# A change to a kernel

A Trainium2 kernel in raw Bass. Each change is traced through the code before it is run; then its result is given, and at the end why.

## The inputs

From the reference program:

~~~python
D_MODEL = 1024
BATCH = 1
SEQ = 512
DEPTH = 2
N_MIXERS = 2
N_ATTN_LAYERS = (DEPTH + 1) // 2
N_RWKV_LAYERS = DEPTH // 2
HEAD_DIM = 64
N_HEADS = D_MODEL // HEAD_DIM
N_META = 16
BLOCK = 128
D_FF = ((-(-8 * D_MODEL // 3)) + 255) // 256 * 256
DECAY_LORA = max(32, int(round(1.8 * D_MODEL ** 0.5 / 32)) * 32)
AAA_LORA = max(32, int(round(1.8 * D_MODEL ** 0.5 / 32)) * 32)
MV_LORA = max(32, int(round(1.3 * D_MODEL ** 0.5 / 32)) * 32)
GATE_LORA = max(32, int(round(0.6 * D_MODEL ** 0.8 / 32)) * 32)
RMS_EPS = 1e-6
GN_EPS = 64e-5
L2_EPS = 1e-12
kernel_name = 'hybrid_stickbreak_rwkv7_block'
_drawn_inputs = setup_inputs
def setup_inputs(seed: int = 0) -> dict:
    key = jax.random.key(seed)
    ks = jax.random.split(key, 32)
    D, H, N, F = D_MODEL, N_HEADS, HEAD_DIM, D_FF
    NA, NR = N_ATTN_LAYERS, N_RWKV_LAYERS
    def nrm(k, shape, scale):
        return jax.random.normal(k, shape, jnp.float32) * scale
    return {
        'x': nrm(ks[0], (BATCH, SEQ, D), 1.0),
        'meta_tokens': nrm(ks[1], (N_META, D), 1.0),
        'attn_norm': 1.0 + nrm(ks[2], (NA, D), 0.05),
        'w_qkv': nrm(ks[3], (NA, D, 3 * D), D ** -0.5),
        'w_o_attn': nrm(ks[4], (NA, D, D), D ** -0.5),
        'rwkv_norm': 1.0 + nrm(ks[5], (NR, D), 0.05),
        'rwkv_mu': jax.random.uniform(ks[6], (NR, 6, D), jnp.float32),
        'w_rkv': nrm(ks[7], (NR, 3, D, D), D ** -0.5),
        'w_o_rwkv': nrm(ks[8], (NR, D, D), D ** -0.5),
        'w0': jax.random.uniform(ks[9], (NR, D), jnp.float32, minval=-6.5, maxval=-1.5),
        'w1': nrm(ks[10], (NR, D, DECAY_LORA), D ** -0.5),
        'w2': nrm(ks[11], (NR, DECAY_LORA, D), DECAY_LORA ** -0.5),
        'a0': nrm(ks[12], (NR, D), 0.1),
        'a1': nrm(ks[13], (NR, D, AAA_LORA), D ** -0.5),
        'a2': nrm(ks[14], (NR, AAA_LORA, D), AAA_LORA ** -0.5),
        'v0': 1.0 + nrm(ks[15], (NR, D), 0.1),
        'v1': nrm(ks[16], (NR, D, MV_LORA), D ** -0.5),
        'v2': nrm(ks[17], (NR, MV_LORA, D), MV_LORA ** -0.5),
        'g1': nrm(ks[18], (NR, D, GATE_LORA), D ** -0.5),
        'g2': nrm(ks[19], (NR, GATE_LORA, D), GATE_LORA ** -0.5),
        'k_k': 0.85 + nrm(ks[20], (NR, D), 0.05),
        'k_a': 1.0 + nrm(ks[21], (NR, D), 0.05),
        'r_k': nrm(ks[22], (NR, H, N), 0.1),
        'ln_x_w': 1.0 + nrm(ks[23], (NR, D), 0.05),
        'ln_x_b': nrm(ks[24], (NR, D), 0.01),
        'ffn_norm': 1.0 + nrm(ks[25], (DEPTH, D), 0.05),
        'w_ffn_in': nrm(ks[26], (DEPTH, D, 2 * F), D ** -0.5),
        'w_ffn_out': nrm(ks[27], (DEPTH, F, D), F ** -0.5),
        'final_norm': 1.0 + nrm(ks[28], (D,), 0.05),
    }
def setup_inputs(seed=0):
    import zlib
    import numpy as np
    out = dict(_drawn_inputs(seed))
    spreads = {}
    factors = {'w1': 2.951,
     'w2': 2.902,
     'a0': 3.776,
     'v0': 72.452,
     'k_k': 2.712,
     'ln_x_w': 2.853,
     'ln_x_b': 8.0,
     'v1': 2.739,
     'v2': 2.753}
    for name, (base, spread) in spreads.items():
        noise = np.random.default_rng([zlib.crc32(name.encode()), seed]).standard_normal(out[name].shape)
        drawn = base * np.exp(spread * noise) if base else spread * noise
        out[name] = jnp.asarray(drawn.astype(out[name].dtype))
    for name, factor in factors.items():
        out[name] = (out[name] * factor).astype(out[name].dtype)
    return out
~~~

## The kernel

This version passes the check below. Parts that the changes do not touch are left out, as marked.

~~~python
import math
import concourse.bass as bass
from concourse import mybir
from concourse.alu_op_type import AluOpType as ALU
from contextlib import ExitStack
F32 = mybir.dt.float32
F32R = mybir.dt.float32r
ACT = mybir.ActivationFunctionType
ds = bass.ds
P = 128
D = 1024
T = 528
META = 16
SEQ = T - META
KT = D // P
# ... lines 16 to 26 left out
CHUNKS = -(-T // C)
TP = CHUNKS * C
PAD = TP - T
# ... lines 30 to 84 left out
def vcol(k, name, which=0):
# ... lines 86 to 88 left out
    rows, _, cols = src.shape
# ... lines 90 to 92 left out
def split_lo(k, j, kt):
    k.nc.vector.tensor_tensor(k.w_lo[j][:, 0:kt, :], k.raw[j][:, 0:kt, :],
                              k.w_hi[j][:, 0:kt, :].bitcast(F32), ALU.subtract).then_inc(k.lo_ready[j].h, 1)
# ... lines 96 to 99 left out
def gemm_sync(k, sp, g, nxt):
# ... lines 101 to 107 left out
    if nxt is not None:
# ... lines 109 to 129 left out
class Attention:
# ... lines 131 to 152 left out
        b.rows = area.tile("rows", [P, 2, P])
# ... lines 154 to 176 left out
    def wait_freed(self, eng, i):
        eng.wait_ge(self.k.psum_free[i % 2].h, i // 2 + 2)
# ... lines 179 to 198 left out
        for n, (name, which) in enumerate(VECTORS):
# ... lines 200 to 279 left out
    def vector(self, dve):
# ... lines 281 to 285 left out
        def low(m):
            dve.wait_ge(self.xh_r.h, m + 1)
            nc.vector.scalar_tensor_tensor(k.x_lo[:, m, :], k.res[:, m, :], gain(m), k.x_hi[:, m, :].bitcast(F32), ALU.mult,
                                           ALU.subtract).then_inc(self.xl_r.h, 1)
# ... lines 290 to 318 left out
        def rest_low(p, hp):
            n = 4 * p + 2 * hp + 1
            dve.wait_ge(self.rhi_r.h, n + 1)
            nc.vector.tensor_tensor(self.part(b.rest_lo[hp], 1), self.part(b.rest[hp], 1),
                                    self.part(b.rest_hi[hp], 1).bitcast(F32), ALU.subtract).then_inc(self.rlo_far.h, 1)
        def later_keys(p, hp):
# ... lines 325 to 327 left out
            for step, (to, width, skip) in enumerate(((2, 16, 128), (1, 144, 128), (0, 272, 128))):
# ... lines 329 to 331 left out
                nc.vector.tensor_tensor(own, own, b.rest[hp][:, at[to + 1]:at[to + 1] + width], ALU.add)\
                    .then_inc(self.add_r.h, 1)
        def sums_low(p, hp):
            dve.wait_ge(self.shi_r.h, 2 * p + hp + 1)
            nc.vector.tensor_tensor(b.sum_lo[hp][:], b.rest[hp][:, 512:SCORES], b.sum_hi[hp][:].bitcast(F32),
                                    ALU.subtract).then_inc(self.slo_r.h, 1)
# ... lines 338 to 358 left out
        for p in range(PAIRS):
# ... lines 360 to 389 left out
            nc.vector.tensor_tensor(b.o_lo[:, p, 0:META], k.psg[:, 1, 0:META], b.o_hi[:, p, 0:META].bitcast(F32), ALU.subtract)
            nc.vector.tensor_tensor(b.o_lo[:, p, META:T], k.psg[:, 0, :], b.o_hi[:, p, META:T].bitcast(F32),
                                    ALU.subtract).then_inc(self.olo_r.h, 1)
            if not last:
                evict(3 * p + 4, 1)
    def gpsimd(self, pool):
# ... lines 396 to 424 left out
        nc.gpsimd.tensor_tensor(b.acc[:], b.sq[0][:], b.sq[1][:], ALU.add).then_inc(self.acc_r.h, 2)
        for m in range(2, KT - 1):
            pool.wait_ge(self.sq_r.h, m + 1)
            pool.wait_ge(self.acc_r.h, m)
            nc.gpsimd.tensor_tensor(b.acc[:], b.acc[:], b.sq[m % 2][:], ALU.add).then_inc(self.acc_r.h, 1)
        for p in range(PAIRS):
            for hp in range(2):
                n = 4 * p + 2 * hp
                pool.wait_ge(self.rhi_r.h, n + 1)
                nc.gpsimd.tensor_tensor(self.part(b.rest_lo[hp], 0), self.part(b.rest[hp], 0),
                                        self.part(b.rest_hi[hp], 0).bitcast(F32), ALU.subtract).then_inc(self.rlo_near.h, 1)
# ... lines 436 to 616 left out
        out.append(Gemm(columns(w_in, (0, KT), lambda i, j, half=half: j * FT + half * FHALF + i), KT, FHALF,
                        fresh=fresh and half == 0))
# ... lines 619 to 633 left out
def unit_products(k, pe, u, rows, spans, x_hi, x_lo, first, last):
    j = u % 2
    for c, (at, size) in enumerate(spans):
# ... lines 637 to 644 left out
class Mlp:
    def __init__(self, k, n, wo, stages, nxt, first):
        self.k, self.n, self.nxt, self.tail, self.first = k, n, nxt, n == 1, first
        self.u0 = 2 * k.bodies
        self.spans = [(0, HALF), (HALF, HALF)] if n == 0 else [(META, SEQ)]
        self.t0 = self.spans[0][0]
        self.size = self.spans[0][1]
# ... lines 652 to 658 left out
        if nxt is not None:
# ... lines 660 to 669 left out
    def psum(self, j):
        return self.k.psg[:, 2 * j:2 * j + len(self.spans), 0:self.size]
# ... lines 672 to 679 left out
    def out_part(self, pe, i, t):
        for c in range(len(self.spans)):
# ... lines 682 to 684 left out
    def wait_done(self, eng, i):
        u = self.u0 + i
        eng.wait_ge(self.k.unit_done[u % 2].h, u // 2 + 1)
    def wait_freed(self, eng, i):
        u = self.u0 + i
        eng.wait_ge(self.k.psum_free[u % 2].h, u // 2 + 2)
# ... lines 691 to 710 left out
    def scalar(self, act, b):
# ... lines 712 to 721 left out
        nc.scalar.activation(self.cols(k.rstd), k.psx[:, 0:len(self.spans), 0:self.size], ACT.Ln, scale=1.0 / D,
# ... lines 723 to 743 left out
    def vector(self, dve, b):
        k, nc = self.k, self.k.nc
        def accumulate(m):
            dve.wait_ge(self.sq_r.h, m + 1)
            if m == 1:
                nc.vector.tensor_tensor(b.acc[:, self.t0:T], b.sq[0][:, self.t0:T], b.sq[1][:, self.t0:T],
                                        ALU.add).then_inc(self.acc_r.h, 2)
            elif m > 1:
                dve.wait_ge(self.acc_r.h, m)
                nc.vector.tensor_tensor(b.acc[:, self.t0:T], b.acc[:, self.t0:T], b.sq[m % 2][:, self.t0:T],
                                        ALU.add).then_inc(self.acc_r.h, 1)
        def accumulate_tail(m, c=0):
            cols = slice(self.t0, T) if self.tail else slice(c * HALF, c * HALF + HALF)
            dve.wait_ge(self.sq_r.h, KT * (1 + c) + m + 1)
            if m == 1:
                nc.vector.tensor_tensor(b.acc[:, cols], b.sq[0][:, cols], b.sq[1][:, cols], ALU.add).then_inc(self.acc_r.h, 2)
            elif m > 1:
                dve.wait_ge(self.acc_r.h, KT + (KT - 1) * c + m)
                nc.vector.tensor_tensor(b.acc[:, cols], b.acc[:, cols], b.sq[m % 2][:, cols], ALU.add).then_inc(self.acc_r.h, 1)
        def low(m):
            dve.wait_ge(self.xh_r.h, m + 1)
            nc.vector.scalar_tensor_tensor(b.x_lo[:, m, self.t0:T], k.res[:, m, self.t0:T], self.gain(m),
                                           b.x_hi[:, m, self.t0:T].bitcast(F32), ALU.mult,
                                           ALU.subtract).then_inc(self.xl_r.h, 1)
        def residual(i, m):
            self.wait_done(dve, i)
            if self.n == 0 and i == 0:
                row = k.res[:, m, :]
                nc.vector.tensor_tensor(row[:, 0:HALF], row[:, 0:HALF], self.bank(i, 0), ALU.add)
                nc.vector.tensor_tensor(row[:, HALF:T], row[:, HALF:T], self.bank(i, 1), ALU.add).then_inc(self.freed(i), 1)
                return
            if self.n == 0 and i == 1:
                row = self.cols(k.res[:, m, :])
                nc.vector.tensor_tensor(row, row, k.psx[:, 0:2, 0:HALF], ALU.add).then_inc(self.freed(i), 1)
                return
            row = self.cols(k.res[:, m, :])
            nc.vector.tensor_tensor(row, row, self.psum(i % 2), ALU.add).then_inc(self.freed(i), 1)
        def residual_half(i, m, c):
            self.wait_done(dve, i)
            row = k.res[:, m, c * HALF:c * HALF + HALF]
            nc.vector.tensor_tensor(row, row, self.bank(i, c), ALU.add).then_inc(self.freed(i), 1)
        def last_halves():
            first = self.nxt
            first.small_low(dve)
            beside = {1: 'N0 N1 M0 N2', 2: 'M1 L0 N3 M2', 3: 'L1 N4 M3 L2', 4: 'N5 M4 L3 N6', 5: 'M5 L4 N7 M6', 6: 'L5 M7 L6 L7'}
            for c in range(2):
                for m in range(KT):
# ... lines 791 to 794 left out
                    ops = beside.get(m, '').split() if c else []
# ... lines 796 to 816 left out
        for half in range(2):
            for r in range(FHALF):
# ... lines 819 to 839 left out
                if r == FHALF - 1:
                    dve.wait_ge(self.mh_r.h, c + 1)
                    nc.vector.tensor_tensor(b.mid_lo[:, r, self.t0:T], b.up[:, self.t0:T],
                                            b.mid_hi[:, r, self.t0:T].bitcast(F32), ALU.subtract).then_inc(self.ml_r.h, 1)
# ... lines 844 to 885 left out
    def next_norm(self, act, b):
        k, nc, first = self.k, self.k.nc, self.nxt
# ... lines 888 to 896 left out
        beside = {1: 'P0 P1 H0', 2: 'P2 H1 P3', 3: 'H2 P4 H3', 4: 'P5 H4 P6', 5: 'H5 P7', 6: 'H6 H7'}
        for c in range(2):
            for m in range(KT):
# ... lines 900 to 909 left out
                if c == 1:
                    for op in beside.get(m, '').split():
# ... lines 912 to 962 left out
    def gpsimd(self, pool, b):
# ... lines 964 to 969 left out
        for half in range(2):
            for r in range(FHALF - 1):
                c = half * FHALF + r
                pool.wait_ge(self.mh_r.h, c + 1)
                nc.gpsimd.tensor_tensor(b.mid_lo[:, r, self.t0:T], b.up[:, self.t0:T],
                                        b.mid_hi[:, r, self.t0:T].bitcast(F32), ALU.subtract).then_inc(self.ml_r.h, 1)
    def tensor(self, pe, b):
# ... lines 977 to 982 left out
        def products(i, rows, x_hi, x_lo, count, spans=None):
            return unit_products(k, pe, self.u0 + i, rows, spans or self.spans, x_hi, x_lo, 0, count - 1)
# ... lines 985 to 990 left out
        for half in range(2):
            for i in range(self.gate_unit(half, 0), self.out_unit(half, 0)):
                u = begin(i)
                if i == KT:
# ... lines 995 to 997 left out
                    for c in range(1, len(self.spans)):
# ... lines 999 to 1001 left out
                    for c in range(len(self.spans)):
# ... lines 1003 to 1005 left out
                    for c, (at, size) in enumerate(self.spans):
# ... lines 1007 to 1012 left out
            for m in range(2 * KT if halved else KT):
                i = self.out_unit(half, m)
                u = begin(i)
                spans = [m // KT] if halved else range(len(self.spans))
                if m == 0:
                    for c in spans:
# ... lines 1019 to 1023 left out
                    for c in spans:
                        done = self.part(pe, i, FHALF - 1, b.mid_hi, b.mid_lo, FHALF, c)
                else:
                    for c in spans:
# ... lines 1028 to 1037 left out
    def part(self, pe, i, t, x_hi, x_lo, count, c):
        k, (at, size) = self.k, self.spans[c]
# ... lines 1040 to 1046 left out
        k, first = self.k, self.first
# ... lines 1048 to 1082 left out
def mlp_first(k, att, wo, stages, nxt, r):
# ... lines 1084 to 1086 left out
    arr = 4 * KT * TP
    mids, rows = Area(k.nc, r.base + 4 * arr, r.put_base), Area(k.nc, r.base + 2 * arr, r.base + 3 * arr)
# ... lines 1089 to 1092 left out
def mlp_last(k, wo, stages, out, r):
# ... lines 1094 to 1096 left out
    row, arr, mid = 4 * T, 4 * KT * TP, 4 * FHALF * T
# ... lines 1098 to 1125 left out
    for n, (first, second, rank) in LORA.items():
# ... lines 1127 to 1131 left out
    for n, which in (('r', 0), ('k', 1), ('v_big', 2)):
# ... lines 1133 to 1135 left out
def real(t, m):
    return t[:, ds(m, 1), PAD:TP].rearrange("p o (a b) -> p (o a) b", a=2)
def row(t, m, cols=slice(None)):
    return t[:, ds(m, 1), cols].rearrange("p o t -> p (o t)")
def repeated(t, width):
    rows, parts, _ = t.shape
    return t[:, :, 0:width].rearrange("p t (o l) -> p t o l", o=1).broadcast_to([rows, parts, P // width, width])
# ... lines 1143 to 1156 left out
V2, W2, G1, A1, A2 = 2, 11, 14, 20, 22
V_UNITS = (0, 1, 3, 4, 5, 6, 7, 8)
# ... lines 1159 to 1161 left out
MIX_V, MIX_W, MIX_K, MIX_G, MIX_A, MIX_R = (KT * n for n in range(6))
class Front:
    def __init__(self, k, d, r, mus, lora, u0):
        self.k, self.d, self.r, self.u0 = k, d, r, u0
        mixed = [('v', 2), ('w', 3), ('k', 1), ('g', 5), ('a', 4), ('r', 0)]
        self.mu = [mus[n] for n, _ in mixed]
        self.omu = [which for _, which in mixed]
# ... lines 1169 to 1172 left out
        for second, name in ((V2, 'v'), (W2, 'w'), (A2, 'a')):
# ... lines 1174 to 1177 left out
        for units, name in ((V_UNITS, 'v_big'), (K_UNITS, 'k'), (R_UNITS, 'r')):
            for m, i in enumerate(units):
                self.srcs[i] = lora[name].src(m // 2, m % 2)
        (self.const_r, self.rs_r, self.pads_r, self.xn_r, self.part_r, self.mix_r, self.hi_r, self.even_r, self.odd_r,
         self.spilled, self.vf_in, self.hid_h, self.hid_l, self.turn_d, self.turn_r, self.v_step,
         self.sq_r, self.sums_d, self.spread_d, self.clip_r, self.root_r, self.norm_r, self.ka_r, self.kk_r, self.gh_hi,
         self.small_in, self.small_r, self.small_d) = (
            k.sem("f_" + n) for n in (
                "const", "rstd", "pads", "h", "part", "mixed", "x_hi", "lo_even", "lo_odd", "spilled", "v_first_in",
                "hid_hi", "hid_lo", "second", "second_read", "v_step", "k_sq", "k_sums", "spread", "clip", "root",
# ... lines 1188 to 1194 left out
    def small_low(self, dve):
        self.small_lo(dve, 0)
# ... lines 1197 to 1200 left out
    def small_lo(self, dve, n):
        r, width = self.r, self.widths[n]
        dve.wait_ge(self.small_r.h, 2 * n + 1)
        self.k.nc.vector.tensor_tensor(by_width(r.small_lo[n][:], width), repeated(r.small_raw[n], width),
                                       by_width(r.small_hi[n][:].bitcast(F32), width), ALU.subtract).then_inc(self.small_r.h, 1)
# ... lines 1206 to 1209 left out
    def dest(self, n):
# ... lines 1211 to 1214 left out
        return r.b_hi[:, m, :], low[:, m, PAD:TP]
    def wait_done(self, eng, i):
        u = self.u0 + i
        eng.wait_ge(self.k.unit_done[u % 2].h, u // 2 + 1)
    def wait_freed(self, eng, i):
        u = self.u0 + i
        eng.wait_ge(self.k.psum_free[u % 2].h, u // 2 + 2)
# ... lines 1222 to 1225 left out
    def spans(self, n):
        return [(META, SEQ)] if n >= MIX_R else [(0, HALF), (HALF, HALF)]
    def wait_low(self, eng, n):
        eng.wait_ge((self.odd_r if n % 2 else self.even_r).h, KT // 2 + n // 2 + 1)
    def wait_low_half(self, eng, m, c):
        eng.wait_ge((self.odd_r if m % 2 else self.even_r).h, c * KT // 2 + m // 2 + 1)
# ... lines 1232 to 1245 left out
    def mix_half(self, dve, m, c):
# ... lines 1247 to 1250 left out
        self.k.nc.vector.scalar_tensor_tensor(tmp, self.r.xn[:, m, self.cols(c)], self.mu[0](m), tmp, ALU.mult,
                                              ALU.add).then_inc(self.mix_r.h, 1)
# ... lines 1253 to 1256 left out
    def low_half(self, dve, m, c):
        hi, lo = self.dest(m)
        dve.wait_ge(self.hi_r.h, KT * c + m + 1)
        self.k.nc.vector.tensor_tensor(lo[:, self.cols(c)], self.r.tmp[m][:, self.cols(c)], hi[:, self.cols(c)].bitcast(F32),
                                       ALU.subtract).then_inc((self.odd_r if m % 2 else self.even_r).h, 1)
    def weights_hi(self, act, i):
        if i in (V2, W2, A2):
            act.wait_ge(self.small_in.h, 16 * {V2: 5, W2: 6, A2: 7}[i])
        if i in self.narrow:
            k, j, u, width = self.k, (self.u0 + i) % 2, self.u0 + i, self.narrow[i]
            act.wait_ge(k.raw_loaded[j].h, 16 * (u // 2 + 1))
            act.wait_ge(k.unit_done[j].h, u // 2)
            k.nc.scalar.activation(by_width(k.w_hi[j][:, 0:KT, :], width), repeated(k.raw[j][:, 0:KT, :], width), ACT.Copy)\
                .then_inc(k.hi_ready[j].h, 1)
            return
        unit_hi(self.k, act, self.u0 + i, KT)
    def weights_lo(self, dve, i):
        k, j = self.k, (self.u0 + i) % 2
        if i == V2:
            dve.wait_ge(k.hi_ready[j].h, (self.u0 + i) // 2 + 1)
            k.nc.vector.tensor_tensor(k.w_hi[j][C:P, 0:KT, :], k.raw[j][C:P, 0:KT, :],
                                      k.w_hi[j][C:P, 0:KT, :].bitcast(F32), ALU.subtract).then_inc(k.lo_ready[j].h, 1)
            return
        if i in self.narrow:
            width = self.narrow[i]
            dve.wait_ge(k.hi_ready[j].h, (self.u0 + i) // 2 + 1)
            k.nc.vector.tensor_tensor(by_width(k.w_lo[j][:, 0:KT, :], width), repeated(k.raw[j][:, 0:KT, :], width),
                                      by_width(k.w_hi[j][:, 0:KT, :].bitcast(F32), width), ALU.subtract)\
                .then_inc(k.lo_ready[j].h, 1)
            return
        unit_lo(k, dve, self.u0 + i, KT)
    def part(self, act, n):
        m = n % KT
        self.wait_low(act, n - AHEAD)
        self.k.nc.scalar.activation(self.r.tmp[n % AHEAD][:], self.r.xn[:, m, 1:T + 1], ACT.Copy,
                                    scale=self.r.omu[:, self.omu[n // KT], m:m + 1]).then_inc(self.part_r.h, 1)
    def mix(self, dve, n):
        m, tmp = n % KT, self.r.tmp[n % AHEAD]
        dve.wait_ge(self.part_r.h, KT + n + 1)
        self.k.nc.vector.scalar_tensor_tensor(tmp[:], self.r.xn[:, m, 0:T], self.mu[n // KT](m), tmp[:], ALU.mult,
                                              ALU.add).then_inc(self.mix_r.h, 1)
    def high(self, act, n):
        if n == MIX_W:
            act.wait_ge(self.spilled.h, 16)
        if n == MIX_G:
            act.wait_ge(self.small_d.h, 2)
        if n in (MIX_K, MIX_A, MIX_R):
            self.wait_done(act, {MIX_K: V_UNITS[-1], MIX_A: G1 + 1, MIX_R: K_UNITS[-1]}[n])
        act.wait_ge(self.mix_r.h, KT + n + 1)
# ... lines 1306 to 1311 stand in the diff
    def sync(self, sp):
        k, r = self.k, self.r
        for i in range(2, FRONT_UNITS):
            unit_load(k, sp, self.u0 + i, self.srcs[i], KT)
            if i in (V2, W2, A2):
                rank = self.srcs[i].shape[0]
                for at in range(rank, P, rank):
                    sp.dma_start(k.raw[(self.u0 + i) % 2][at:at + rank, 0:KT, :], self.srcs[i]).then_inc(self.small_in.h, 16)
            if i == 3:
                sp.wait_ge(self.rs_r.h, 2)
                sp.dma_start(r.kk_in[:, :, PAD:TP], k.v_first).then_inc(self.vf_in.h, 16)
                sp.dma_start(k.res_kept, k.res[:]).then_inc(self.spilled.h, 16)
    def scalar(self, act):
        k, r, nc = self.k, self.r, self.k.nc
        def second(which, out, bias):
            for m in range(KT):
                if m < KT - 1:
                    act.wait_ge(self.turn_d.h, (KT - 1) * which + m + 1)
                else:
                    self.wait_done(act, (V2, W2, A2)[which])
                nc.scalar.activation(real(out, m), k.psx[:, 2 * (m % 2):2 * (m % 2) + 2, 0:HALF], ACT.Sigmoid,
                                     bias=bias(m)).then_inc(self.turn_r.h, 1)
        def evict(out, units, m):
            self.wait_done(act, units[m])
            nc.scalar.activation(real(out, m), halves(k, (self.u0 + units[m]) % 2), ACT.Copy)\
# ... lines 1337 to 1345 left out
        def v_copy(m):
            self.wait_done(act, V_UNITS[m])
            nc.scalar.activation(real(r.vv, m), halves(k, (self.u0 + V_UNITS[m]) % 2), ACT.Copy)\
                .then_inc(self.freed(V_UNITS[m]), 1)
        def r_evict(m):
            i = R_UNITS[m]
            self.wait_done(act, i)
            nc.scalar.activation(r.rr[:, m, C:TP], k.psg[:, 2 * ((self.u0 + i) % 2), :], ACT.Copy)\
# ... lines 1354 to 1358 left out
        def k_evict(m):
            act.wait_ge(self.v_step.h, 3 * m + 3)
            evict(r.kk_in, K_UNITS, m)
        def square(m):
            if m >= 2:
                act.wait_ge(self.sums_d.h, m - 1)
            self.wait_freed(act, K_UNITS[m] if m else W2)
            nc.scalar.activation(r.sq[m % 2][:].rearrange("p (a b) -> p a b", a=2), real(r.kk_in, m), ACT.Square,
                                 scale=vcol(k, 'k_k')(m)).then_inc(self.sq_r.h, 1)
        def key_scale(m):
            if m >= 2:
                act.wait_ge(self.kk_r.h, 2 * (m - 1))
            act.wait_ge(self.turn_r.h, 2 * KT + m + 1)
            nc.scalar.activation(r.ka[m % 2], r.aa[:, m, PAD:TP], ACT.Identity, scale=vcol(k, 'k_a')(m),
                                 bias=r.omka[:, m:m + 1]).then_inc(self.ka_r.h, 1)
        def parts(first, last):
            for n in range(first, last + 1):
                self.part(act, n)
        def highs(first, last):
            for n in range(first, last + 1):
                self.high(act, n)
        self.part_half(act, 0, 1)
        self.part_half(act, 1, 1)
        for m in range(KT):
            self.high_half(act, m, 1)
            if m + 2 < KT:
                self.part_half(act, m + 2, 1)
        nc.scalar.preload_act_table_set("sigmoid_and_others")
        hidden_v()
# ... lines 1388 to 1423 stand in the diff
        k_evict(0)
        parts(24, 27)
        self.weights_hi(act, 12)
        k_evict(1)
        second(1, r.gs, vcol(k, 'w0'))
        self.weights_hi(act, 13)
        square(0)
        highs(24, 27)
        parts(28, 29)
        self.weights_hi(act, 14)
        k_evict(2)
        parts(30, 31)
        highs(28, 31)
        self.weights_hi(act, 15)
        k_evict(3)
        square(1)
        self.weights_hi(act, 16)
        gate_hidden(0)
        square(2)
        parts(32, 35)
        self.weights_hi(act, 17)
        gate_hidden(1)
        square(3)
        highs(32, 35)
        self.weights_hi(act, 18)
        k_evict(4)
        square(4)
        parts(36, 39)
        self.weights_hi(act, 19)
        k_evict(5)
        square(5)
        highs(36, 39)
        self.weights_hi(act, 20)
        k_evict(6)
        square(6)
        parts(40, 47)
        self.weights_hi(act, 21)
        highs(40, 43)
        k_evict(7)
        highs(44, 47)
        square(7)
        hidden_a()
        self.weights_hi(act, 22)
        self.weights_hi(act, 23)
        r_evict(0)
        second(2, r.aa, vcol(k, 'a0'))
        self.weights_hi(act, 24)
# ... lines 1471 to 1474 left out
        self.weights_hi(act, 25)
# ... lines 1476 to 1479 left out
        self.weights_hi(act, 26)
        r_evict(2)
        key_scale(2)
        key_scale(3)
        self.weights_hi(act, 27)
        r_evict(3)
        key_scale(4)
        key_scale(5)
        self.weights_hi(act, 28)
        r_evict(4)
        key_scale(6)
        key_scale(7)
        self.weights_hi(act, 29)
        nc.scalar.preload_act_table_set("natural_log_exp_and_others")
        act.wait_ge(self.norm_r.h, 2)
        nc.scalar.activation(r.ch.w_ext[:, :, 1:C + 1], r.gs[:, :, 0:C], ACT.Exp, scale=DECAY)
        nc.scalar.activation(r.ch.w_inv[:], r.gs[:, :, 0:C], ACT.Exp, scale=-DECAY).then_inc(r.ch.exps.h, 1)
        r_evict(5)
        r_evict(6)
        r_evict(7)
    def vector(self, dve):
        k, r, nc = self.k, self.r, self.k.nc
        def mixed(*ns):
            for n in ns:
                self.mix(dve, n)
        def lowered(*ns):
# ... lines 1506 to 1520 stand in the diff
                part = r.hid_s[at:at + rank, :].rearrange("p (a b) -> p a b", a=2)
                last = nc.vector.tensor_tensor(part, ps[at:at + rank], part.bitcast(F32), ALU.subtract)
            last.then_inc(done, 1)
        def key_unit(m):
            dve.wait_ge(self.spread_d.h, m + 1)
            nc.vector.scalar_tensor_tensor(real(r.xn, m), real(r.kk_in, m), vcol(k, 'k_k')(m),
                                           k.psx[:, 2 * (m % 2):2 * (m % 2) + 2, 0:HALF], ALU.mult,
                                           ALU.mult).then_inc(self.kk_r.h, 1)
            dve.wait_ge(self.ka_r.h, m + 1)
            nc.vector.tensor_tensor(real(r.kk_in, m), real(r.kk_in, m), r.ka[m % 2].rearrange("p (a b) -> p a b", a=2),
                                    ALU.mult).then_inc(self.kk_r.h, 1)
        def running(m):
            if m == 0:
                dve.wait_ge(self.turn_r.h, 2 * KT)
            done = nc.vector.tensor_tensor_scan(r.gs[:, m, :], r.reset[:], r.gs[:, m, :], 0.0, ALU.mult, ALU.add)
            if m == KT - 1:
                done.then_inc(self.norm_r.h, 1)
        self.normalize_half(dve, 0, 1)
        self.normalize_half(dve, 1, 1)
        self.mix_half(dve, 0, 1)
        for m in range(2, KT):
            self.normalize_half(dve, m, 1)
            self.mix_half(dve, m - 1, 1)
            self.low_half(dve, m - 2, 1)
        self.mix_half(dve, KT - 1, 1)
        self.low_half(dve, KT - 2, 1)
# ... lines 1547 to 1582 stand in the diff
        self.weights_lo(dve, 11)
        mixed(24, 25, 26, 27)
        self.weights_lo(dve, 12)
        self.weights_lo(dve, 13)
        lowered(24, 26)
        mixed(28, 29)
        self.weights_lo(dve, 14)
        mixed(30, 31)
        lowered(28, 30)
        self.weights_lo(dve, 15)
        dve.wait_ge(self.pads_r.h, 5)
        running(0)
        running(1)
        self.weights_lo(dve, 16)
        mixed(32, 33, 34, 35)
        self.weights_lo(dve, 17)
        lowered(32, 34)
        running(2)
        self.weights_lo(dve, 18)
        mixed(36, 37, 38, 39)
        self.weights_lo(dve, 19)
        lowered(36, 38)
        running(3)
        self.weights_lo(dve, 20)
        mixed(*range(40, 48))
        self.weights_lo(dve, 21)
        lowered(40, 42, 44, 46)
# ... lines 1610 to 1625 left out
        nc.vector.tensor_tensor(r.ghid_lo, r.ghid[:, 0, :], r.ghid_hi[:, 0, :].bitcast(F32), ALU.subtract)
        for at in (G_REST, 3 * G_REST):
            part = slice(at, at + G_REST)
            nc.vector.tensor_tensor(r.ghid_hi[part, 1, :], r.ghid[part, 1, :], r.ghid_hi[part, 1, :].bitcast(F32), ALU.subtract)
# ... lines 1630 to 1640 left out
        nc.vector.memset(r.ch.w_ext[:, :, 0:1], 1.0).then_inc(self.v_step.h, 1)
        dve.wait_ge(self.v_step.h, 3 * KT + 1)
# ... lines 1643 to 1646 left out
    def gpsimd(self, pool):
# ... lines 1648 to 1650 left out
        nc.gpsimd.tensor_scalar(r.omu[:], k.vec[:, at:at + 6, :], -1.0, 1.0, ALU.mult, ALU.add).then_inc(self.const_r.h, 1)
        nc.gpsimd.tensor_scalar(r.omka[:], k.vec[:, n, :], -1.0, 1.0, ALU.mult, ALU.add)
        nc.gpsimd.memset(r.heads[:], 0.0).then_inc(k.pads.h, 1)
        pool.wait_ge(k.pads.h, 1)
        nc.gpsimd.memset(r.heads[0:HD, 0:HD], 1.0)
        nc.gpsimd.memset(r.heads[HD:P, HD:P], 1.0).then_inc(k.pads.h, 1)
        pool.wait_ge(k.pads.h, 2)
        nc.gpsimd.memset(r.pick[:], 1.0).then_inc(k.pads.h, 1)
        nc.gpsimd.memset(r.put[:], 1.0).then_inc(k.pads.h, 1)
        pool.wait_ge(k.pads.h, 4)
        nc.gpsimd.affine_select(out=r.pick[:], in_=r.pick[:], compare_op=ALU.is_ge, fill=0.0, base=0,
                                pattern=[[2 * HD, KT], [-HD, H]], channel_multiplier=1).then_inc(k.pads.h, 1)
        nc.gpsimd.affine_select(out=r.put[:], in_=r.put[:], compare_op=ALU.is_ge, fill=0.0, base=0,
                                pattern=[[2 * HD, KT], [1, P]], channel_multiplier=-HD).then_inc(k.pads.h, 1)
        pool.wait_ge(k.pads.h, 6)
        nc.gpsimd.affine_select(out=r.pick[:], in_=r.pick[:], compare_op=ALU.is_ge, fill=0.0, base=HD - 1,
                                pattern=[[-2 * HD, KT], [HD, H]], channel_multiplier=-1).then_inc(k.pads.h, 1)
        nc.gpsimd.affine_select(out=r.put[:], in_=r.put[:], compare_op=ALU.is_ge, fill=0.0, base=HD - 1,
                                pattern=[[-2 * HD, KT], [-1, P]], channel_multiplier=HD).then_inc(k.pads.h, 1)
        pool.wait_ge(k.pads.h, 8)
        chunk_masks(k, r.ch, pool)
        pool.wait_ge(self.rs_r.h, 1)
        nc.gpsimd.memset(r.xn[:, :, 0:1], 0.0).then_inc(self.pads_r.h, 1)
        pool.wait_ge(self.rs_r.h, 2)
        nc.gpsimd.memset(r.reset[:], 1.0).then_inc(k.pads.h, 1)
        pool.wait_ge(k.pads.h, 9)
        nc.gpsimd.memset(r.reset[:].rearrange("p (c t) -> p c t", t=C)[:, :, 0:1], 0.0)
        for t in (r.aa, r.vv, r.kk_in, r.gs):
# ... lines 1679 to 1684 stand in the diff
            pool.wait_ge(self.kk_r.h, 2 * m + 1)
            pool.wait_ge(self.ka_r.h, m + 1)
            done = nc.gpsimd.tensor_tensor(r.aa[:, m, PAD:TP], r.aa[:, m, PAD:TP], r.xn[:, m, PAD:TP], ALU.mult)
        done.then_inc(k.pads.h, 1)
        pool.wait_ge(k.pads.h, 10)
        pool.wait_ge(r.ch.exps.h, 1)
        pool.wait_ge(self.sums_d.h, KT)
        pool.wait_ge(self.kk_r.h, 2 * KT)
        nc.gpsimd.tensor_tensor(r.ch.bk[:, :, 0, :], r.aa[:, :, 0:C], r.ch.w_inv[:], ALU.mult)
        nc.gpsimd.tensor_tensor(r.ch.bk[:, :, 1, :], r.kk_in[:, :, 0:C], r.ch.w_inv[:], ALU.mult)
    def tensor(self, pe, second_sums):
        k, r, nc = self.k, self.r, self.k.nc
        def begin(i):
            u = self.u0 + i
# ... lines 1699 to 1711 stand in the diff
            begin(i)
            for c in range(len(self.spans(first))):
                for t in range(KT):
                    row_products(i, first + t, c)
        def unit_by_rows(i, first):
            begin(i)
            for t in range(KT):
                self.wait_low(pe, first + t)
                for c in range(len(self.spans(first))):
                    row_products(i, first + t, c)
        def second_begin(i):
            u = self.u0 + i
            pe.wait_ge(k.lo_ready[u % 2].h, u // 2 + 1)
            pe.sem_inc(k.psum_free[u % 2].h, 1)
        def second_row(i, which, m):
            j = (self.u0 + i) % 2
            s = KT * which + m
            if s >= 2:
                pe.wait_ge(self.turn_r.h, s - 1)
            for half in range(2):
                cols = slice(half * HALF, half * HALF + HALF)
                parts = (k.w_hi[j],) if i == V2 else (k.w_hi[j], k.w_lo[j])
                for w in parts:
                    done = nc.tensor.matmul(k.psx[:, 2 * (m % 2) + half, 0:HALF], w[:, m, :], r.hid_s[:, cols],
# ... lines 1736 to 1752 stand in the diff
            w_hi, w_lo = r.small_hi[which], r.small_lo[which]
            for a, (w, x) in enumerate(((w_hi, hi), (w_hi, lo), (w_lo, hi))):
                done = nc.tensor.matmul(k.psx[:, 2 + c, 0:HALF], w[:, t, :], x[:, at:at + size],
                                        start=t == 0 and a == 0, stop=t == KT - 1 and a == 2)
            if t == KT - 1 and c == 1:
                done.then_inc(self.small_d.h, 1)
        def head_sums(*ms):
            for m in ms:
                pe.wait_ge(self.sq_r.h, m + 1)
                if m == 0:
                    pe.wait_ge(self.turn_r.h, 2 * KT)
                for half in range(2):
                    done = nc.tensor.matmul(k.psx[0:H, half, 0:HALF], r.pick[:, m, :],
                                            r.sq[m % 2][:, half * HALF:(half + 1) * HALF], start=m == 0, stop=m == KT - 1)
                done.then_inc(self.sums_d.h, 1)
        def spread(*ms):
            for m in ms:
                if m == 0:
                    pe.wait_ge(self.turn_r.h, 3 * KT)
                    pe.wait_ge(self.norm_r.h, 1)
                elif m >= 2:
                    pe.wait_ge(self.kk_r.h, 2 * m - 3)
                for half in range(2):
                    done = nc.tensor.matmul(k.psx[:, 2 * (m % 2) + half, 0:HALF], r.put[:, m, :],
                                            r.n16[:, half * HALF:(half + 1) * HALF], start=True, stop=True)
# ... lines 1778 to 1784 left out
        for i in V_UNITS[0:2]:
            begin(i)
            for t in range(KT):
                row_products(i, t, 0)
        for t in range(KT):
            self.wait_low_half(pe, t, 1)
            small_row(0, t, 1)
            row_products(V_UNITS[0], t, 1)
        for t in range(KT):
            row_products(V_UNITS[1], t, 1)
        pe.wait_ge(self.hid_l.h, 1)
        unit_beside(V_UNITS[2], MIX_V, V2, 0)
        for i in V_UNITS[3:]:
            unit(i, MIX_V)
        pe.wait_ge(self.turn_r.h, KT)
# ... lines 1800 to 1810 left out
        unit_by_rows(G1, MIX_G)
        unit(G1 + 1, MIX_G)
# ... lines 1813 to 1838 left out
def chunk_masks(k, ch, pool):
# ... lines 1840 to 1842 left out
    for t, value in fills:
        nc.gpsimd.memset(t[:], value).then_inc(ch.mk.h, 1)
# ... lines 1845 to 1847 left out
        rows = slice(C * hp, C * hp + C)
# ... lines 1849 to 1870 left out
def chunk_stage(k, r, g2, wo):
    nc = k.nc
    with ExitStack() as tmp:
# ... lines 1874 to 1923 left out
        def steps(eng, step):
# ... lines 1925 to 1930 left out
        with nc.Block() as block:
# ... lines 1932 to 1943 left out
            def _(act):
# ... lines 1945 to 1947 left out
                def copy_v(n):
                    nc.scalar.activation(vc[:, :, 1, :], chunk(r.vv, n), ACT.Copy).then_inc(vc_r.h, 1)
# ... lines 1950 to 2008 left out
            def _(pool):
                def products(n):
# ... lines 2011 to 2014 left out
                    nc.gpsimd.tensor_tensor(bk[:, :, 1, :], chunk(r.kk_in, n), ch.w_inv[:], ALU.mult).then_inc(bk_r.h, 1)
# ... lines 2016 to 2020 left out
                nc.gpsimd.tensor_tensor(r.center, r.center, k.ident[:], ALU.add)
# ... lines 2022 to 2026 left out
            def _(dve):
                def products(n, p):
# ... lines 2029 to 2032 left out
                    else:
                        nc.vector.tensor_tensor(ar[p][:, :, 0, :], chunk(r.xn, n), ch.w_ext[:, :, 0:C], ALU.mult)
                        nc.vector.tensor_tensor(ar[p][:, :, 1, :], chunk(r.rr, n), ch.w_ext[:, :, 1:C + 1],
# ... lines 2036 to 2038 left out
                def first_xt(n, p):
# ... lines 2040 to 2044 left out
                    nc.vector.tensor_tensor(odd, odd, eye_cols(1), ALU.add).then_inc(xt_r.h, 1)
                def first_xs(n):
# ... lines 2047 to 2050 left out
                    nc.vector.tensor_tensor(even, even, eye_cols(0), ALU.add).then_inc(xs_r.h, 1)
# ... lines 2052 to 2057 left out
                def next_xt(n, p, e):
                    dve.wait_ge(dx_d.h, level_count(n, e))
                    if e == levels - 1:
                        for rows in (slice(0, HC), slice(C, C + HC)):
                            part = xt[p][rows, :, HC:C]
                            last = nc.vector.tensor_tensor(part, part, dt_ps[rows, :, :], ALU.subtract)
                        last.then_inc(xt_r.h, 1)
                    else:
                        w = 2 ** (e + 1)
                        part = block_cols_of_pairs(xt[p][:], w, 1)
                        nc.vector.tensor_tensor(part, part, dt_ps.rearrange("p m (g w) -> p m g w", w=w),
                                                ALU.subtract).then_inc(xt_r.h, 1)
                def next_xs(n, e):
                    w = 2 ** (e + 1)
                    if e == levels - 2:
                        nc.vector.tensor_tensor(xs[:, :, 0:w], xs[:, :, 0:w], dx_ps[:, :, 0:w], ALU.subtract)\
                            .then_inc(xs_r.h, 1)
                    elif e < levels_of(n) - 1:
                        part = block_cols_of_pairs(xs[:], w, 0)
                        nc.vector.tensor_tensor(part, part, dx_ps.rearrange("p m (g w) -> p m g w", w=w),
                                                ALU.subtract).then_inc(xs_r.h, 1)
# ... lines 2079 to 2095 left out
                def step(c, q, chain, prep, ahead):
                    n, p = c + 1, 1 - q
                    if c == 0:
                        dve.wait_ge(g_split.h, 1)
                        nc.vector.tensor_tensor(r.g_lo[:], r.g_raw[:, 0], r.g_hi[:, 0].bitcast(F32), ALU.subtract)
                        nc.vector.tensor_tensor(r.g_hi[C:P, 1], r.g_raw[C:P, 1], r.g_hi[C:P, 1].bitcast(F32),
                                                ALU.subtract).then_inc(g_split.h, 1)
# ... lines 2103 to 2106 left out
                    if chain:
                        dve.wait_ge(av_r.h, c + 1)
                        if c:
                            dve.wait_ge(w_d.h, c)
                            nc.vector.scalar_tensor_tensor(wt[:], wy_ps, -1.0, av[q][:], ALU.mult, ALU.subtract)\
# ... lines 2112 to 2137 left out
                    if chain and prep:
                        dve.wait_ge(s_d.h, c + 1)
                        nc.vector.tensor_tensor(ch.state[:], ch.state[:], s_ps, ALU.add).then_inc(s_step.h, 1)
# ... lines 2141 to 2152 left out
            def _(pe):
# ... lines 2154 to 2191 left out
                def quads(n, p, half, parts=(0, 1)):
                    if half == 0 and parts[0] == 0:
                        pe.wait_ge(uvv_r.h, n + 1)
                    elif half == 1 and parts[0] == 0:
                        pe.wait_ge(arm_r.h, 2 * n + 1)
                    first = half * KT + parts[0] * KT // 2
                    size = P if n else C
                    for h, m, rows in heads[first:first + len(parts) * KT // 2]:
# ... lines 2200 to 2202 left out
                    if parts[-1] == 1:
# ... lines 2204 to 2211 left out
                def times_x(n, p, e, beside=None):
# ... lines 2213 to 2218 left out
                    for m in range(KT):
                        if beside is not None:
                            for h, _, rows in heads[2 * m:2 * m + 2]:
                                beside(m, rows)
# ... lines 2223 to 2351 left out
def rwkv_arrays(k):
# ... lines 2353 to 2362 left out
    r.gs, r.aa, r.rr, r.xn, r.vv, r.kk_in = (area.tile(n, [P, KT, TP]) for n in ("gs", "aa", "rr", "xn", "vv", "kk_in"))
    r.free = area.at
    first = Area(k.nc, r.free, SBUF_END)
# ... lines 2366 to 2369 left out
    r.tmp = [r.aa[:, q, PAD:TP] for q in range(AHEAD)]
    r.hid = area.tile("hid", [P, T])
    r.reset = area.tile("reset", [P, TP])
# ... lines 2373 to 2387 left out
    r.small_lo = [k.nc.alloc_sbuf_tensor_at(f"{n}1_lo", [P, KT, P], F32R, offset=at)
# ... lines 2389 to 2395 left out
    r.b_lo = [k.nc.alloc_sbuf_tensor_at(f"x_b_lo{n}", [P, KT, TP], F32R, offset=r.base + 2 * n * 4 * KT * TP) for n in range(2)]
    rows = k.res[:].rearrange("p a b -> p (a b)")
# ... lines 2398 to 2402 left out
class Output:
    def __init__(self, k, r):
# ... lines 2405 to 2410 left out
        self.late = slice(C, TP)
# ... lines 2412 to 2436 left out
    def vector(self, dve):
        k, r, nc = self.k, self.r, self.k.nc
        lnw, lnb, rk = vcol(k, 'ln_x_w'), vcol(k, 'ln_x_b'), vcol(k, 'r_k')
        def product(m):
            if m >= 2:
                dve.wait_ge(self.sums_d.h, m - 1)
            nc.vector.scalar_tensor_tensor(self.prod[m % 2], r.rr[:, m, self.late], rk(m), r.kk_in[:, m, self.late], ALU.mult,
                                           ALU.mult).then_inc(self.prod_r.h, 1)
        def finish(m):
# ... lines 2446 to 2450 left out
            nc.vector.scalar_tensor_tensor(self.u[q], self.u[q], lnb(m), self.bon[q], ALU.add, ALU.add)\
# ... lines 2452 to 2456 left out
        def low(m):
            dve.wait_ge(self.xh_r.h, m + 1)
            nc.vector.tensor_tensor(k.x_lo[:, m, META:T], self.fin[m % 2], k.x_hi[:, m, META:T].bitcast(F32), ALU.subtract)\
# ... lines 2460 to 2462 left out
        for m in range(KT):
            q = m % 2
            dve.wait_ge(self.sums_d.h, m + 1)
            nc.vector.tensor_tensor(self.bon[q], self.bonus[q], r.vv[:, m, self.late], ALU.mult).then_inc(self.bon_r.h, 1)
# ... lines 2467 to 2528 left out
~~~

## The check

Each version is built for the chip and then run in the instruction-level simulator with its race detector on. The run must end, and the outputs must be finite and agree with the reference within bounds. A version can fail by a data race, a semaphore race, a deadlock, NaN or inf, wrong values, a read of memory that it has not written, or a refusal by the build. The simulator fills memory that was never written with NaN and refuses most reads of bytes that still belong to an earlier tile.

## Change 1, to the kernel above

~~~diff
--- before.py
+++ after.py
@@ -1306,6 +1306,8 @@
         self.k.nc.scalar.activation(self.dest(n)[0], self.r.tmp[n % AHEAD][:], ACT.Copy).then_inc(self.hi_r.h, 1)
     def low(self, eng, n):
         hi, lo = self.dest(n)
+        if n // KT == MIX_G // KT:
+            eng.wait_ge(self.v_step.h, 3 * (n % KT) + 2)
         eng.wait_ge(self.hi_r.h, KT + n + 1)
         eng.tensor_tensor(lo, self.r.tmp[n % AHEAD][:], hi.bitcast(F32), ALU.subtract)\
             .then_inc((self.odd_r if n % 2 else self.even_r).h, 1)
@@ -1388,36 +1390,35 @@
         v_copy(0)
         self.weights_hi(act, 2)
         parts(8, 9)
+        self.weights_hi(act, 3)
         v_copy(1)
-        self.weights_hi(act, 3)
-        parts(10, 11)
         second(0, r.rr, vcol(k, 'v0'))
         self.weights_hi(act, 4)
+        parts(10, 11)
         highs(8, 11)
         parts(12, 13)
+        self.weights_hi(act, 5)
         v_copy(2)
-        self.weights_hi(act, 5)
         self.small_hi(1)
         parts(14, 15)
         highs(12, 13)
+        self.weights_hi(act, 6)
         v_copy(3)
-        self.weights_hi(act, 6)
         highs(14, 15)
         parts(16, 18)
+        self.weights_hi(act, 7)
         v_copy(4)
-        self.weights_hi(act, 7)
         parts(19, 21)
+        self.weights_hi(act, 8)
         v_copy(5)
-        self.weights_hi(act, 8)
         parts(22, 23)
+        self.weights_hi(act, 9)
         v_copy(6)
-        self.weights_hi(act, 9)
-        highs(16, 19)
+        self.weights_hi(act, 10)
+        v_copy(7)
+        highs(16, 23)
         act.wait_ge(self.small_d.h, 2)
         nc.scalar.activation(r.hid[:].rearrange("p (a b) -> p a b", a=2), self.small_ps(), ACT.Tanh).then_inc(self.hid_h.h, 1)
-        v_copy(7)
-        self.weights_hi(act, 10)
-        highs(20, 23)
         act.wait_ge(self.hid_h.h, 2)
         nc.scalar.activation(r.hid_s[:], r.hid[:], ACT.Copy).then_inc(self.hid_h.h, 1)
         self.weights_hi(act, 11)
@@ -1506,15 +1507,6 @@
             for n in ns:
                 self.low(nc.vector, n)
                 self.low(nc.vector, n + 1)
-        def v_evict(m):
-            first, out = r.kk_in[:, m, PAD:TP], r.vv[:, m, PAD:TP]
-            self.wait_freed(dve, V_UNITS[m] if m else V2)
-            nc.vector.tensor_tensor(first, first, out, ALU.subtract).then_inc(self.v_step.h, 1)
-            dve.wait_ge(self.turn_r.h, m + 1)
-            dve.wait_ge(self.v_step.h, 3 * m + 1)
-            nc.vector.tensor_tensor(first, first, r.rr[:, m, PAD:TP], ALU.mult).then_inc(self.v_step.h, 1)
-            dve.wait_ge(self.v_step.h, 3 * m + 2)
-            nc.vector.tensor_tensor(out, out, first, ALU.add).then_inc(self.v_step.h, 1)
         def hidden_low(index, rank, ps, done):
             dve.wait_ge(self.hid_h.h, index + 1)
             for at in range(rank, P, 2 * rank):
@@ -1547,36 +1539,25 @@
         self.low_half(dve, KT - 1, 1)
         hidden_low(0, LORA['v'][2], self.small_ps(), self.hid_l.h)
         self.weights_lo(dve, 2)
-        mixed(8, 9)
+        mixed(8)
         self.weights_lo(dve, 3)
-        mixed(10, 11)
-        dve.wait_ge(self.vf_in.h, 16)
-        v_evict(0)
+        mixed(9, 10, 11)
         self.weights_lo(dve, 4)
-        v_evict(1)
         lowered(8, 10)
         mixed(12, 13)
         self.weights_lo(dve, 5)
-        v_evict(2)
         mixed(14, 15)
         lowered(12)
+        self.small_lo(dve, 1)
         self.weights_lo(dve, 6)
-        self.small_lo(dve, 1)
-        v_evict(3)
         lowered(14)
         mixed(16, 17, 18)
         self.weights_lo(dve, 7)
-        v_evict(4)
-        mixed(19, 20, 21)
+        mixed(19, 20, 21, 22, 23)
         self.weights_lo(dve, 8)
-        v_evict(5)
-        mixed(22, 23)
         self.weights_lo(dve, 9)
-        lowered(16, 18)
-        v_evict(6)
         self.weights_lo(dve, 10)
-        lowered(20, 22)
-        v_evict(7)
+        lowered(16, 18, 20, 22)
         dve.wait_ge(self.hid_h.h, 3)
         nc.vector.tensor_tensor(r.hid_s[C:P, :], r.hid[C:P, :], r.hid_s[C:P, :].bitcast(F32), ALU.subtract)\
             .then_inc(self.hid_l.h, 1)
@@ -1679,6 +1660,16 @@
             if t is r.gs:
                 pool.wait_ge(self.small_d.h, 1)
             nc.gpsimd.memset(t[:, :, 0:PAD], 0.0).then_inc(self.pads_r.h, 1)
+        pool.wait_ge(self.vf_in.h, 16)
+        for m in range(KT):
+            first, value = r.kk_in[:, m, PAD:TP], r.vv[:, m, PAD:TP]
+            self.wait_freed(pool, V_UNITS[m] if m else V2)
+            nc.gpsimd.tensor_tensor(first, first, value, ALU.subtract).then_inc(self.v_step.h, 1)
+            pool.wait_ge(self.turn_r.h, m + 1)
+            pool.wait_ge(self.v_step.h, 3 * m + 1)
+            nc.gpsimd.tensor_tensor(first, first, r.rr[:, m, PAD:TP], ALU.mult).then_inc(self.v_step.h, 1)
+            pool.wait_ge(self.v_step.h, 3 * m + 2)
+            nc.gpsimd.tensor_tensor(value, value, first, ALU.add).then_inc(self.v_step.h, 1)
         pool.wait_ge(self.mix_r.h, 7 * KT)
         nc.gpsimd.memset(r.xn[:, :, 0:PAD], 0.0).then_inc(self.pads_r.h, 1)
         for m in range(KT):
@@ -1699,13 +1690,15 @@
             pe.wait_ge(k.lo_ready[u % 2].h, u // 2 + 1)
             pe.wait_ge(k.psum_free[u % 2].h, u // 2 + 1)
             return u % 2
-        def row_products(i, n, c):
+        def row_products(i, n, c, beside=None, each=3):
             j, t = (self.u0 + i) % 2, n % KT
             hi, lo = self.dest(n)
             at, size = self.spans(n)[c]
             for a, (w, x) in enumerate(((k.w_hi[j], hi), (k.w_hi[j], lo), (k.w_lo[j], hi))):
                 done = nc.tensor.matmul(k.psg[:, 2 * j + c, 0:size], w[:, t, :], x[:, at:at + size],
                                         start=t == 0 and a == 0, stop=t == KT - 1 and a == 2)
+                if beside is not None and a % each == each - 1:
+                    beside()
             if t == KT - 1 and c == len(self.spans(n)) - 1:
                 done.then_inc(k.unit_done[j].h, 1)
         def unit(i, first):
@@ -1736,17 +1729,19 @@
                                             start=w is parts[0], stop=w is parts[-1])
             done.then_inc(self.turn_d.h if m < KT - 1 else k.unit_done[j].h, 1)
         def unit_beside(i, first, s, which):
+            rows = iter(range(2, KT))
+            each = 3 if len(self.spans(first)) > 1 else 1
+            def beside():
+                for m in rows:
+                    second_row(s, which, m)
+                    return
             second_begin(s)
             second_row(s, which, 0)
             second_row(s, which, 1)
             begin(i)
-            m = 2
             for c in range(len(self.spans(first))):
                 for t in range(KT):
-                    row_products(i, first + t, c)
-                    if m < KT:
-                        second_row(s, which, m)
-                        m += 1
+                    row_products(i, first + t, c, beside, each)
         def small_row(which, n, c):
             t, (hi, lo) = n % KT, self.dest(n)
             at, size = self.spans(n)[c]
~~~

### Trace

1. The diff, in order.
   - `low`: for group MIX_G (n 24..31) adds a wait on `v_step`.
   - `scalar`: reorders `weights_hi(3..10)`, `v_copy`, `parts(10,11)` and `highs(16,23)`. Touches `w_hi`, `tmp`, `vv`, `psum_free`, `hi_r`.
   - `vector`: removes `v_evict` and its calls, and regroups `mixed`, `lowered`, `small_lo(1)`.
   - `gpsimd`: adds the v loop over `kk_in`, `vv`, `rr`, with `v_step`.
   - `row_products` and `unit_beside`: second rows now go in through a callback, between products (psg against psx banks).

2. Legality of the new Pool operands. `first`, `value` and `r.rr[:, m, PAD:TP]` are slices of `area.tile(n, [P, KT, TP])`, all SBUF and all from partition 0. For the v products, PSUM is still read only by `v_copy` on ScalarE. The Trainium skill's PSUM page forbids GpSimd only PSUM, so three SBUF operands are legal.

3. Data reaching the Pool loop.
   - `kk_in` comes from the DMA with `.then_inc(self.vf_in.h, 16)`; Pool waits 16.
   - `vv[m]` comes from `v_copy(m)`, whose activation increments `freed(V_UNITS[m])`; Pool runs `wait_freed`.
   - For m=0 it waits as for V2 (i=2), one count further on the same parity, so both `v_copy(0)` and the PE's `sem_inc` in `second_begin` must be in. Their mutual order therefore does not matter. m=1 uses i=1, m=2 uses i=3, m=7 uses i=8; each lands on its own count, because `begin` of the next unit of that parity waits for it.
   - `rr[m]` comes from `second(0, ...)` with `turn_r`; Pool waits m+1.

4. Pool to Pool dependencies. The GPSIMD page says consecutive Pool instructions are no barrier between cores. The subtract gives 3m+1, waited for before the multiply; the multiply gives 3m+2, waited for before the add. The add of m and the subtract of m+1 touch different rows. Each core takes instructions in order and an instruction completes when all eight cores have, so increments arrive in order. Closed by `pool.wait_ge(self.v_step.h, 3 * m + 2)`.

5. Does anything overwrite `rr` while Pool still reads it? `b_lo[1]` sits at `r.base + 2 * 4*KT*TP`. If `r.base` is the start of `gs`, that is the third array, `rr`; `b_lo[0]` is `gs`. The choice in `dest` is left out. MIX_W lows are written while `second(0)` fills `rr`, and `second(1, r.gs)` fills `gs` around the MIX_G parts, so MIX_G lows fit `rr`.
   - low(24) waits 2, low(27) waits 11, low(31) waits 23: exactly the multiply that reads `rr[m]`.
   - Lows 32..39 follow low(31) on VectorE, after 23. `r_evict` comes later still.
   - `kk_in[m]` is rewritten by `k_evict(m)` after `v_step` 3m+3, which is the add that last reads it.

6. `v_step` now has two incrementing engines: Pool (24 times) and VectorE's `nc.vector.memset(r.ch.w_ext[:, :, 0:1], 1.0)`. Could the memset's increment stand in for the 24th in `k_evict(7)`? ScalarE runs `highs(40, 43)`, `k_evict(7)`, `highs(44, 47)`. VectorE runs `lowered(40, 42, 44, 46)` before the memset, and low(44) waits for `hi_r` of high(44), which follows `k_evict(7)`'s wait for 24. So the memset is always number 25, matching `3 * KT + 1`.

7. Scalar/Vector/PE cycle, first trips.
   - ScalarE: `weights_hi(2)`, `parts(8, 9)`, `weights_hi(3)` (needs unit 1 done), `v_copy(1)`, `second(0)`. VectorE: `weights_lo(2)`, mixed(8), `weights_lo(3)`, mixed(9,10,11).
   - PE rows 0 and 1 of V2 need lo 2; `begin(3)` needs lo 3 and `v_copy(1)`. None depends on parts 10 or 11.
   - All V2 rows then proceed against `turn_r`, and `weights_hi(4)` gets V2's done. `parts(10, 11)` follows, mixed 10 and 11 follow that, then `weights_lo(4)`. No cycle.

8. Middle trips.
   - `weights_hi(5)` needs unit 3; `weights_hi(6)` needs unit 4, whose lo 4 precedes lowered(8,10). `parts(14, 15)` and `highs(12, 13)` come before `weights_hi(6)`, and VectorE's mixed(14,15), lowered(12) and `small_lo(1)` need only those and `small_hi(1)`, which is earlier.
   - lowered(14) waits highs(14,15), issued after `v_copy(3)` (unit 4).
   - mixed(19..23) before `weights_lo(8)`: parts 22 and 23 come after `weights_hi(8)` and `v_copy(5)`, which need unit 6. Unit 6 needs lo 6 and `v_copy(3)`, both earlier. Part 23 waits low 15, already lowered.

9. Last trips.
   - `weights_hi(9)` needs unit 7, whose lo 7 precedes mixed(19). `weights_hi(10)` needs unit 8, whose lo 8 follows mixed(23) and whose bank is freed by `v_copy(5)`. Neither waits on a high in 16..23.
   - `highs(16, 23)` needs unit 8 done and mixes 16..23, all issued earlier on VectorE. VectorE's lo 9 and lo 10 need only `weights_hi(9)` and `weights_hi(10)`, so lowered(16..22) is reached.
   - Tanh moves after highs 20..23. The order of PE's `small_row(1, ...)` is left out, but low 20..23 formerly came after Tanh on ScalarE, so `small_d` 2 cannot need them.
   - Counters `part_r`, `mix_r`, `hi_r` and even/odd still advance in n order.

10. Waits removed from VectorE: `vf_in`, `psum_free`, `turn_r`, and those of `v_evict` on `v_step`. Did later VectorE writes rest on them? W lows go after `hidden_low(0)`, which waits `hid_h` 1, itself after the first small products. `hid_s[C:P]` is rewritten after `hid_h` 3, and ScalarE reaches that only after all of `second(0)` has consumed V2's products. Later readers of `vv` come after the wait for 25 or after ScalarE's wait for 24.

11. Pool before and after the loop. The pad memsets need `small_d` 1, from early PE rows, and touch only columns 0:PAD. VectorE's `pads_r` 5 is reached before the loop. The later `mix_r` 7*KT needs low 24..31, which need `v_step`; the loop precedes that wait on Pool, so no circle forms.

12. PE callback. With two spans, each=3 fires only at a=2, one row per `row_products`: rows 2..7 in the first six calls, as before. With one span (MIX_R, A2), each=1 puts rows 2..7 after the first six matmuls, i.e. t=0 and 1. Rows go to psx, products to psg, so no zero region is shared. `for m in rows: ... return` takes one row per call. `done` in `row_products` stays its own matmul, so `unit_done` is attached correctly. Row m still waits `turn_r`; for A2, `second(2)` follows only `r_evict(0)`, of an earlier unit, assuming the left-out `R_UNITS[0]` precedes the unit beside A2. `begin` came before row 2 in the old order as well.

13. Weighing. No fault emerges. The riskiest new access is VectorE overwriting `rr` with MIX_G lows while Pool multiplies by it, closed by `eng.wait_ge(self.v_step.h, 3 * (n % KT) + 2)`. Residual doubt lies in the left-out `dest` and PE lines. The forecast is a pass.

Verdict before the run: it passes the check (chance of passing: 85 in 100).

### Result

The version passed the check. It also gave the right result on a Trainium2 chip.

## Why change 1 passed

A near version failed with a data race:

~~~text
RaceCondition: Single-core race (core 0)
WRITE(x_b_lo1_109) without proper synchronization with prior op READ(rr_79) which is Pool instruction #126, but this WRITE is only synchronized with Pool instructions through #124.
Prior Instruction I-3460 :  PL TensorTensor wait:S[f_v_step]>=7 out=[dt.float32@kk_in_82_set+1200:[[4608, 128], [1, 528]]] in=[dt.float32@kk_in_82_set+1200:[[4608, 128], [1, 528]], dt.float32@rr_79_set+1200:[[4608, 128], [1, 528]]] op=AluOpType.mult  update:S[f_v_step]++1
[cut]
~~~

From that version to this one:

~~~diff
--- before.py
+++ after.py
@@ -1307,4 +1307,6 @@
     def low(self, eng, n):
         hi, lo = self.dest(n)
+        if n // KT == MIX_G // KT:
+            eng.wait_ge(self.v_step.h, 3 * (n % KT) + 2)
         eng.wait_ge(self.hi_r.h, KT + n + 1)
         eng.tensor_tensor(lo, self.r.tmp[n % AHEAD][:], hi.bitcast(F32), ALU.subtract)\
~~~

The place most likely to break is the reuse of `rr`. `second(0, r.rr, …)` fills it, Pool's multiply reads row m, and `r.b_lo[1]` lies on the same bytes, so a MIX_G low overwrites row m. The message confirms the overlap: WRITE(x_b_lo1_109) against READ(rr_79).

The added line `eng.wait_ge(self.v_step.h, 3 * (n % KT) + 2)` keeps this right. The multiply of row m raises `v_step` to 3m+2, so n=24 waits for 2, n=26 for 8 and n=31 for 23.

The near version lacks just that wait. Its prior instruction waits for `S[f_v_step]>=7` = 3·2+1 and reads at offset 1200 = 2·576+48, which is row 2's multiply, Pool #126. The write was synchronized with Pool only through #124, which by the loop's order is row 1's add. The message does not print the writing instruction; it is likely `low(26)`.

Before the change `v_evict` ran on VectorE, with `v_evict(7)` ahead of every MIX_G low; its add waited for its multiply, so the reads were finished. Moving it to Pool removed that protection. The deciding rule, that a write on another engine over bytes being read needs a wait that covers the reader's completion, comes from the message and the skill's rule of cross-engine waits.

The trace in hindsight. Step 5 decided it: it found the `rr` overlap and matched the waits 2, 11 and 23 to the multiplies.

Two false steps. Step 5 says that MIX_W lows are written "while `second(0)` fills `rr`"; on ScalarE `highs(8, 11)` comes after `second(0)`, and each low waits for its high, so these lows come after the fill. The overlap it infers still holds, as the near version's message shows. Step 12 says "`second(2)` follows only `r_evict(0)`"; on ScalarE `hidden_a()`, `weights_hi(22)` and `weights_hi(23)` come before it too.

Steps 5, 8 and 12 leaned on left-out lines: `dest` and `r.base`, the value of `AHEAD`, and `R_UNITS`. The near message settles that `x_b_lo1` lies on `rr`. The pass settles for the simulator that the reordering does not deadlock and that `v_step` with two incrementing engines is no semaphore race; the chip run gave the right result.

To carry over. When work moves from one engine to another, list the buffers it reads that a later write reuses under another name, and check that each such writer waits for the count of the last read of that row, or follows a wait that already covers it.
